# A change to a kernel

A Trainium2 kernel in Tile. Each change is traced through the code before it is run; then its result is given, and at the end why.

## The inputs

From the reference program:

~~~python
D_MODEL = 2048
BATCH = 1
SEQ = 256
DEPTH = 1
CHUNK = 64
Q_BLOCK = 128
SB_HEAD_DIM = 128
SB_WIDTH = D_MODEL // 4
SB_HEADS = SB_WIDTH // SB_HEAD_DIM
FOX_HEAD_DIM = 128
FOX_WIDTH = D_MODEL // 4
FOX_HEADS = FOX_WIDTH // FOX_HEAD_DIM
RWKV_HEAD_DIM = 64
RWKV_WIDTH = D_MODEL // 2
RWKV_HEADS = RWKV_WIDTH // RWKV_HEAD_DIM
DECAY_LORA = 64
AAA_LORA = 64
GATE_LORA = 160
RWKV_IN = 3 * RWKV_WIDTH + DECAY_LORA + AAA_LORA + GATE_LORA
N_BRANCHES = 3
N_IN = 3 * SB_WIDTH + 3 * FOX_WIDTH + FOX_HEADS + RWKV_IN + N_BRANCHES * D_MODEL
D_FF = 4 * D_MODEL
RMS_EPS = 1e-6
RWKV_GN_EPS = 64e-5
kernel_name = 'hybrid_sb_fox_rwkv7_block'
_drawn_inputs = setup_inputs
def setup_inputs(seed: int = 0) -> dict:
    key = jax.random.key(seed)
    ks = jax.random.split(key, 24)
    L, D = DEPTH, D_MODEL
    def nrm(k, shape, scale):
        return jax.random.normal(k, shape, jnp.float32) * scale
    return {
        'x': nrm(ks[0], (BATCH, SEQ, D), 1.0),
        'norm_mix_pre': 1.0 + nrm(ks[1], (L, D), 0.05),
        'norm_mix_post': 1.0 + nrm(ks[2], (L, D), 0.05),
        'norm_mlp_pre': 1.0 + nrm(ks[3], (L, D), 0.05),
        'norm_mlp_post': 1.0 + nrm(ks[4], (L, D), 0.05),
        'w_in': nrm(ks[5], (L, D, N_IN), D ** -0.5),
        'b_forget': 1.0 + nrm(ks[6], (L, FOX_HEADS), 0.5),
        'rwkv_mu': jax.random.uniform(ks[7], (L, RWKV_IN), jnp.float32),
        'rwkv_w0': nrm(ks[8], (L, RWKV_WIDTH), 0.5),
        'rwkv_w_up': nrm(ks[9], (L, DECAY_LORA, RWKV_WIDTH), 0.5 * DECAY_LORA ** -0.5),
        'rwkv_a0': nrm(ks[10], (L, RWKV_WIDTH), 0.1),
        'rwkv_a_up': nrm(ks[11], (L, AAA_LORA, RWKV_WIDTH), 0.5 * AAA_LORA ** -0.5),
        'rwkv_g_up': nrm(ks[12], (L, GATE_LORA, RWKV_WIDTH), GATE_LORA ** -0.5),
        'rwkv_k_k': 0.85 + nrm(ks[13], (L, RWKV_WIDTH), 0.05),
        'rwkv_k_a': 1.0 + nrm(ks[14], (L, RWKV_WIDTH), 0.05),
        'rwkv_r_k': nrm(ks[15], (L, RWKV_HEADS, RWKV_HEAD_DIM), 0.1),
        'rwkv_ln_w': 1.0 + nrm(ks[16], (L, RWKV_WIDTH), 0.05),
        'rwkv_ln_b': nrm(ks[17], (L, RWKV_WIDTH), 0.01),
        'w_branch_a': nrm(ks[18], (L, SB_WIDTH, D), SB_WIDTH ** -0.5),
        'w_branch_b': nrm(ks[19], (L, FOX_WIDTH, D), FOX_WIDTH ** -0.5),
        'w_branch_c': nrm(ks[20], (L, RWKV_WIDTH, D), RWKV_WIDTH ** -0.5),
        'w_out': nrm(ks[21], (L, D, D), D ** -0.5),
        'w_mlp_up': nrm(ks[22], (L, D, D_FF), D ** -0.5),
        'w_mlp_down': nrm(ks[23], (L, D_FF, D), D_FF ** -0.5),
    }
def setup_inputs(seed=0):
    import zlib
    import numpy as np
    out = dict(_drawn_inputs(seed))
    spreads = {}
    factors = {'rwkv_k_k': 52.361, 'rwkv_ln_w': 2.799, 'rwkv_ln_b': 25.048}
    for name, (base, spread) in spreads.items():
        noise = np.random.default_rng([zlib.crc32(name.encode()), seed]).standard_normal(out[name].shape)
        drawn = base * np.exp(spread * noise) if base else spread * noise
        out[name] = __import__('jax').numpy.asarray(drawn.astype(out[name].dtype))
    for name, factor in factors.items():
        out[name] = (out[name] * factor).astype(out[name].dtype)
    return out
~~~

## The kernel

This version passes the check below. Parts that the changes do not touch are left out, as marked.

~~~python
import itertools
import math
from contextlib import ExitStack
import numpy as np
import concourse.bass as bass
import concourse.tile as tile
from concourse import mybir
from concourse._compat import with_exitstack
F32 = mybir.dt.float32
F32R = mybir.dt.float32r
AF = mybir.ActivationFunctionType
ALU = mybir.AluOpType
AX = mybir.AxisListType
PSUM = bass.MemoryType.PSUM
T = 256
D = 2048
KT = 16
AHEAD = 1
SHARE = 0.82
HALF = 1024
EPS = 1e-6
CE = -0.5 * math.exp(-0.5)
GN_EPS = 64e-5
WARM = 6
ATT_SCALE = 128.0 ** -0.5
PC = {}
# ... lines 27 to 31 left out
NPAR = _c
MU_R, MU_K, MU_V, MU_X, MU_Y, MU_Z = 0, 8, 16, 24, 25, 26
CC = {}
# ... lines 35 to 39 left out
NCON = _c
NR = 384
@with_exitstack
def hybrid_block(ctx, tc, xt, x, gains, params, consts, lora, gup, wst, out):
    nc = tc.nc
    V, A, G, PE = nc.vector, nc.scalar, nc.gpsimd, nc.tensor
    cpool = ctx.enter_context(tc.tile_pool(name="cpool", bufs=1))
    wpool = ctx.enter_context(tc.tile_pool(name="wpool", bufs=1))
    pkpool = ctx.enter_context(tc.tile_pool(name="pkpool", bufs=1))
    tpool = ctx.enter_context(tc.tile_pool(name="tpool", bufs=1))
    pg = ctx.enter_context(tc.tile_pool(name="pg", bufs=1, space=PSUM))
    pm = ctx.enter_context(tc.tile_pool(name="pm", bufs=1, space=PSUM))
    uid = [0]
    def nm(s):
        uid[0] += 1
        return f"{s}_{uid[0]}"
    def gps():
        return pg.tile([128, 512], F32, tag="gps", name=nm("gps"), bufs=4)
    def mps():
        return pm.tile([128, 512], F32, tag="mps", name=nm("mps"), bufs=4)
    def pk():
        return pkpool.tile([128, 512], F32R, tag="pk", name=nm("pk"), bufs=24)
    def tmp(n=T):
        return tpool.tile([128, T], F32, tag="tmp", name=nm("tmp"), bufs=3)
    ident = cpool.tile([128, 128], F32, name="ident")
    par = cpool.tile([128, NPAR], F32, name="par")
    def C(name, r=slice(0, 128), lo=0, hi=None):
        c0, w = CC[name]
        hi = w if hi is None else hi
        if name == "ident":
            return ident[r, lo:hi]
        if c0 < NR + 128:
            return cr[r, c0 - 128 + lo:c0 - 128 + hi].bitcast(F32)
        return con[r, c0 - 128 - NR + lo:c0 - 128 - NR + hi]
    def CR(name):
        c0 = CC[name][0] - 128
        return cr[:, c0:c0 + 128]
    def twice(o, w, hi, lo):
        PE.matmul(o, w, hi, start=True, stop=False)
        PE.matmul(o, w, lo, start=False, stop=True)
    def P(name, i=0, r=slice(0, 128)):
        return par[r, PC[name] + i:PC[name] + i + 1]
    done = {}
    mix = [None]
    wait = [None]
    fin = [False]
    credit = [0.0]
    hold = [0.0]
    each, hooks = [], []
    def step():
        if mix[0] is None or fin[0] or (wait[0] is not None and wait[0] not in done):
            return False
        wait[0] = None
# ... lines 93 to 107 left out
    def tick(f=1.0):
        credit[0] = min(credit[0] + f * SHARE, 1.5)
        hold[0] -= f
        while hold[0] <= 0 and credit[0] > 0 and step():
            pass
        for f in each:
            f()
        if hooks:
            hooks.pop(0)()
# ... lines 117 to 123 left out
    def wraw(n=None):
        raw = wpool.tile([128, HALF], F32, tag="raw", name=nm("raw"), bufs=3)
        rawdma[0] = nc.sync.dma_start(out=raw, in_=wst[wpos[0] if n is None else n])
        if n is None:
            wpos[0] = jump.get(wpos[0], wpos[0] + 1)
        return raw
    home = [None]
    ahead, top = [AHEAD], [wst.shape[0]]
    def wsplit(raw, n=None, now=True):
        hl = home[0](n) if home[0] else None
        hi, lo = hl or (wpool.tile([128, HALF], F32R, tag=t, name=nm(t), bufs=3) for t in ("whi", "wlo"))
        A.activation(hi, raw, AF.Copy)
        wq.append((hi, lo))
        low = lambda: V.tensor_tensor(lo, raw, hi.bitcast(F32), ALU.subtract)
        return low() if now else low
    def wnext():
        while len(wq) < 1 + ahead[0] and wpos[0] < top[0]:
            n = wpos[0]
            wsplit(wraw(), n)
            if side:
                side.pop(0)()
        return wq.pop(0)
    def gemm(ps, hi, lo, pks, first, last, tick=lambda: None):
        n = len(pks)
        for i in range(n - 1 if last else n):
            PE.matmul(ps, hi[:, i * 128:i * 128 + 128], pks[i], start=first and i == 0, stop=False)
            if i == 5:
                tick()
        for i in range(n):
            PE.matmul(ps[:, 0:T], lo[:, i * 128:i * 128 + 128], pks[i][:, 0:T], start=False, stop=False)
        if last:
            PE.matmul(ps, hi[:, (n - 1) * 128:n * 128], pks[n - 1], start=False, stop=True)
        tick()
    def unit(pks):
        ps = gps()
        for h in range(2):
            hi, lo = wnext()
            gemm(ps, hi, lo, pks[8 * h:8 * h + 8], h == 0, h == 1, tick)
        return ps
    def tok(pks, lag=1, mid=()):
        ps = [gps(), gps()]
        n = len(pks)
        kept = []
        def prod(hl, k0, tt):
            for w, parts in ((hl[0], (0, T)), (hl[1], (0,))):
                for k in (k0, k0 + 1):
                    for part in parts:
                        c = part + tt * 128
                        PE.matmul(ps[tt], pks[k][:, c:c + 128], w[:, (k - k0) * 512:(k - k0) * 512 + 512],
                                  start=k == 0 and part == 0 and w is hl[0], stop=w is hl[1] and k == n - 1)
        for k0 in range(0, n, 2):
            hl = wnext()
            if k0 >= n - 2 * lag:
                prod(hl, k0, 0)
                kept.append((hl, k0))
                tick()
                continue
            for w, parts in ((hl[0], (0, T)), (hl[1], (0,))):
                for k in (k0, k0 + 1):
                    for tt in range(2):
                        for part in parts:
                            c = part + tt * 128
                            PE.matmul(ps[tt], pks[k][:, c:c + 128], w[:, (k - k0) * 512:(k - k0) * 512 + 512],
                                      start=k == 0 and part == 0 and w is hl[0], stop=False)
                    if w is hl[1] or k == k0:
                        tick(0.7 if w is hl[0] else 0.5)
        yield ps[0]
        for i, (hl, k0) in enumerate(kept):
            prod(hl, k0, 1)
            tick()
            if i < len(mid):
                mid[i]()
        yield ps[1]
    def evac(ps, dst):
        b = tmp()
        ins = A.activation(b, ps[:, T:2 * T], AF.Copy)
        V.tensor_tensor(dst, ps[:, 0:T], b, ALU.add)
        return ins
    def split(src, dst, scale=None):
        if scale is None:
            A.activation(dst[:, 0:T], src, AF.Copy)
            V.tensor_tensor(dst[:, T:], src, dst[:, 0:T].bitcast(F32), ALU.subtract)
        else:
            ins = A.activation(dst[:, 0:T], src, AF.Copy, scale=scale)
            V.scalar_tensor_tensor(dst[:, T:], src, scale, dst[:, 0:T].bitcast(F32), ALU.mult, ALU.subtract)
            return ins
    def rsqrt(y, m, t):
        A.activation(t, m, AF.Ln)
        A.activation(y, t, AF.Exp, scale=-0.5)
        V.tensor_tensor(t, y, y, ALU.mult)
        V.tensor_tensor(t, t, m, ALU.mult)
        V.tensor_scalar(t, t, -0.5, 1.5, ALU.mult, ALU.add)
        V.tensor_tensor(y, y, t, ALU.mult)
    p1 = ExitStack()
    rp = p1.enter_context(tc.tile_pool(name="rp", bufs=1))
    con = rp.tile([128, NCON - 128 - NR], F32, name="con")
    cr = rp.tile([128, NR], F32R, name="cr")
    def g1(w=T):
        return rp.tile([128, T], F32, tag="g1", name=nm("g1"), bufs=21)
    z = tmp()
    G.memset(z, 0.0)
    X0 = rp.tile([128, KT, T], F32, tag="SC", name="x0", bufs=1)
    A6 = rp.tile([128, 6, T], F32, tag="b6", name="a6", bufs=1)
    nc.scalar.dma_start(out=par, in_=params)
    dum = cpool.tile([128, 1], F32, name="dum")
    G.memset(dum, 0.0)
    A.activation(dum, dum, AF.Tanh)
    def xload(a, b):
        nc.sync.dma_start(out=X0[:, a:b, :], in_=xt[:, a:b, :])
    raws = {n: wpool.tile([128, HALF], F32, tag="raw", name=nm("raw"), bufs=3) for n in (0, 2)}
# ... lines 234 to 240 left out
    raws[3] = rp.tile([128, 2, 512], F32, tag="m", name="raw3", bufs=4).rearrange("p a b -> p (a b)")
# ... lines 242 to 244 left out
    cst = cpool.tile([128, 4], F32, name="cst")
# ... lines 246 to 249 left out
    omu = cpool.tile([128, 27], F32, name="omu")
    wah = cpool.tile([128, 24], F32, name="wah")
    oka = cpool.tile([128, 8], F32, name="oka")
# ... lines 253 to 259 left out
    behind = [None, None]
    def xsplit(k):
        if k < 6:
            u = rp.tile([128, 512], F32R, tag="BK", name=nm("xpk"), bufs=8)
        elif k < 11:
            u = rp.tile([128, 512], F32R, tag="AX", name=nm("xpk"), bufs=5)
        else:
            u = pk()
        behind[0] = split(X0[:, k, :], u, P("g1", k))
        xpk.append(u)
    def high(u, *ks):
        for k in ks:
            PE.matmul(qb[u], w[u, k // 8][0][:, k % 8 * 128:k % 8 * 128 + 128], xpk[k], start=k == 0, stop=False)
    def low(u, *ks):
        for k in ks:
            PE.matmul(qb[u][:, 0:T], w[u, k // 8][1][:, k % 8 * 128:k % 8 * 128 + 128], xpk[k][:, 0:T], start=False,
                      stop=k == 15)
    qb = [gps() for _ in range(2)]
    w = {(u, 0): [wpool.tile([128, HALF], F32R, tag=t, name=nm(t), bufs=3) for t in ("whi", "wlo")] for u in range(2)}
    def part(u, c, lo):
        c = slice(c, c + 512)
        hi, raw = w[u, 0][0][:, c], raws[2 * u][:, c]
        if lo:
            V.tensor_tensor(w[u, 0][1][:, c], raw, hi.bitcast(F32), ALU.subtract)
        else:
            A.activation(hi, raw, AF.Copy)
    def both(u, *ks):
        high(u, *ks)
        low(u, *ks)
# ... lines 289 to 307 left out
    def whole(n):
        later = wsplit(raws.pop(n), None, False)
        return wq.pop(), later
# ... lines 311 to 329 left out
    def const(dst, src):
        with tc.issue_after(rawdma[0].ins):
            nc.sync.dma_start(out=dst, in_=src)
    ones = rp.tile([128, NR], F32, tag="Pb", name="ones", bufs=1)
    def rounded():
        const(ident, consts[:, 0:128])
        A.activation(cr, ones, AF.Copy)
# ... lines 337 to 340 left out
    rstd = rp.tile([128, T], F32, tag="cs", name="rstd1", bufs=1)
    def square(i):
        xf = X0[:, 2 * i:2 * i + 2, :]
        b = 2 + 2 * (i % 2) if i else 0
        with tc.issue_after(behind[0].ins):
            A.activation(A6[:, b:b + 2, :], xf, AF.Square)
        if i:
            V.tensor_tensor(A6[:, 0:2, :], A6[:, 0:2, :], A6[:, b:b + 2, :], ALU.add)
    def norm():
        ps = mps()
        for i in range(2):
            PE.matmul(ps[:, 0:T], C("ones"), A6[:, i, :], start=i == 0, stop=i == 1)
        ms, t = tmp(), tmp()
        V.tensor_scalar(ms, ps[:, 0:T], 1.0 / D, EPS, ALU.mult, ALU.add)
        rsqrt(rstd, ms, t)
    upk = [pk() for _ in range(KT)]
    def normed(k):
        t = tmp()
        V.scalar_tensor_tensor(t, X0[:, k, :], P("g1", k), rstd, ALU.mult, ALU.mult)
        split(t, upk[k])
    col = rp.tile([128, T], F32, tag="lw", name="rstdt", bufs=1)
    def column():
        ps = mps()
        for tt in range(2):
            PE.matmul(ps[:, tt * 4:tt * 4 + 4], rstd[:, tt * 128:tt * 128 + 128], C("ident", lo=0, hi=4), start=True,
                      stop=True)
        V.tensor_copy(col[:, 0:8], ps[:, 0:8])
    qk = []
    def scaled(i):
        V.tensor_tensor(qk[i], qk[i], rstd, ALU.mult)
    todo = [lambda i=i: square(i) for i in range(8)] + [norm] + [lambda k=k: normed(k) for k in range(3)] + [column] +\
           [lambda k=k: normed(k) for k in range(3, 9)]
    for h, n in enumerate((0, 0, 4, 4, 1, 3, 4, 3)):
        ps = qb[h] if h < 2 else unit(xpk)
        qk.append(g1())
        behind[1] = evac(ps, qk[h])
        if h > 4:
            scaled(h)
# ... lines 379 to 381 left out
    def later(i):
        normed(9 + i)
        if i < 5:
            scaled(i)
    side.extend(lambda i=i: later(i) for i in range(7))
    done["sbq"], done["sbk"] = qk[:4], qk[4:]
    def sb_mix():
        yield ("need", "sb")
        q, k, v = done["sbq"], done["sbk"], done["sbv"]
        B = rp.tile([128, 2, 4, 384], F32, tag="SC", name="sbt", bufs=1)
        z, t = B[:, 0], B[:, 1]
        m0 = rp.tile([128, 4, 384], F32, tag="b6", name="sbm", bufs=1)
        zh, zl = [], []
        for h in range(4):
            ps = mps()
            PE.matmul(ps[:, 0:256], k[h][:, 0:128], q[h], start=True, stop=True)
            PE.matmul(ps[:, 256:384], k[h][:, 128:256], q[h][:, 128:256], start=True, stop=True)
            A.activation(z[:, h, :], ps[:, 0:384], AF.Copy, scale=ATT_SCALE)
            yield ("stage", 0.1, 0.0) if h == 1 else 0.1
        for hp in range(2):
# ... lines 402 to 406 left out
        A.activation(t, t, AF.Ln, bias=1.0)
# ... lines 408 to 415 left out
        for hp in range(2):
            hs = slice(2 * hp, 2 * hp + 2)
            for l in (zh, zl):
                l.append(rp.tile([128, 2, 384], F32R, tag="m", name=nm("zs"), bufs=4))
# ... lines 420 to 455 left out
    def fox_mix():
        yield ("need", "fox")
        q, k, v, f = done["foxq"], done["foxk"], done["foxv"], done["zz"]
        R = slice(32, 36)
        W = rp.tile([128, 16 * 256], F32, tag="SC", name="foxt", bufs=1)
        F6 = rp.tile([128, 6, T], F32, tag="b6", name="foxf", bufs=1)
# ... lines 462 to 464 left out
        lf, m0, one = F6[R, 0, :], F6[R, 1, :], F6[R, 2, :]
# ... lines 466 to 469 left out
        A.activation(lf, lf, AF.Ln, bias=1.0)
# ... lines 471 to 473 left out
        ls = rp.tile([128, 2, T], F32R, tag="m", name="ls", bufs=4)
        sel = cpool.tile([128, 4], F32R, name="sel")
# ... lines 476 to 480 left out
        for tt in range(2):
            PE.matmul(ps[:, tt * 4:tt * 4 + 4], lf[:, tt * 128:tt * 128 + 128], C("ident", R, 32, 36),
                      start=True, stop=True)
        sm = cpool.tile([128, 40], F32, name="foxsm")
        ct, mx, nm_, su, ri = (sm[:, 8 * i:8 * i + 8] for i in range(5))
# ... lines 486 to 508 left out
        for h in range(4):
            A.activation(w[:, h, 0:128], w[:, h, 0:128], AF.Exp, bias=nm_[:, h:h + 1], accum_out=su[:, h:h + 1])
            A.activation(w[:, h, 128:384], w[:, h, 128:384], AF.Exp, bias=nm_[:, 4 + h:5 + h],
                         accum_out=su[:, 4 + h:5 + h])
        yield ("stage", 0.1)
        V.reciprocal(ri, su)
        for h in range(4):
            V.tensor_scalar(w[:, h, 0:128], w[:, h, 0:128], ri[:, h:h + 1], None, ALU.mult)
            V.tensor_scalar(w[:, h, 128:384], w[:, h, 128:384], ri[:, 4 + h:5 + h], None, ALU.mult)
            yield ("stage" if h == 3 else "go", 0.4, 3)
        for hp in range(2):
            for h in (2 * hp, 2 * hp + 1):
# ... lines 521 to 523 left out
                A.activation(pT[:, h, :], ps[:, 0:384], AF.Copy)
            yield ("stage", 0.2)
        out = []
        for hp in range(2):
            for h in (2 * hp, 2 * hp + 1):
# ... lines 529 to 533 left out
                out.append(y)
            yield ("stage", 0.8)
        done["yb"] = out
    def shift(ps, i, dst, n=128):
        b, t = tmp(), tmp()
        zp = rp.tile([128, T + 1], F32, tag="zp", name=nm("zp"), bufs=2)
        G.memset(zp[:, 0:1], 0.0)
        A.activation(b[0:n], ps[0:n, T:2 * T], AF.Copy)
        V.tensor_tensor(t[0:n], ps[0:n, 0:T], b[0:n], ALU.add)
        A.activation(zp[0:n, 1:T + 1], t[0:n], AF.Copy, scale=P("mu", i, slice(0, n)))
        V.scalar_tensor_tensor(dst, t[0:n], omu[0:n, i:i + 1], zp[0:n, 0:T], ALU.mult, ALU.add)
    yc = [None] * 8
    def rwkv_lora():
        yield ("need", "lora")
        xl, sy, zz = done["zx"], done["zy"], done["zz"]
        A.activation(xl[0:64], xl[0:64], AF.Tanh)
        sz = zz[0:32]
        for s in (sy, sz):
            A.activation(s, s, AF.Tanh, scale=0.5)
            V.tensor_scalar(s, s, 0.5, 0.5, ALU.mult, ALU.add)
        A.activation(zz[32:64], sz, AF.Copy)
        xs = rp.tile([128, 2, T], F32R, name="xs")
        A.activation(xs[:, 0, :], xl, AF.Copy)
        V.tensor_tensor(xs[:, 1, :], xl, xs[:, 0, :].bitcast(F32), ALU.subtract)
        done["xl"], done["sy"], done["sz"] = xs, sy, zz
        yield 1.5
    def pair(tag="AX", bufs=5):
        return rp.tile([128, 2, T], F32R, tag=tag, name=nm("hl"), bufs=bufs)
    def heads(ps, hi, lo):
        twice(ps, CR("bones"), *(t.rearrange("p a b -> p (a b)") for t in (hi, lo)))
    def rwkv_half(hf):
        PR = range(4 * hf, 4 * hf + 4)
        xl, sy, sz = done["xl"], done["sy"], done["sz"]
        kn, kx = {}, {}
        B6 = rp.tile([128, 6, T], F32, tag="b6", name=nm("b6"), bufs=1)
        rin = [B6[:, i, :] for i in range(4)]
        lraw = rp.tile([128, 512], F32, tag="Ti", name=nm("lor"), bufs=1)
        with tc.issue_after(behind[1].ins):
            nc.scalar.dma_start(out=lraw, in_=lora[:, 512 * hf:512 * hf + 512])
        lor = [rp.tile([128, 512], F32R, tag=t, name=nm("lors"), bufs=1) for t in ("Pb", "rh")]
        hls = []
        for i2 in range(2):
            hi, lo = pair(), pair()
            for i, p in enumerate(PR[2 * i2:2 * i2 + 2]):
                yield ("need", f"k{p}")
                kx[p] = done[f"k{p}"]
                s = tmp()
                A.activation(s, kx[p], AF.Square, scale=P("kk", p))
                A.activation(hi[:, i, :], s, AF.Copy)
                V.tensor_tensor(lo[:, i, :], s, hi[:, i, :].bitcast(F32), ALU.subtract)
# ... lines 584 to 586 left out
        V.tensor_tensor(lor[1], lraw, lor[0].bitcast(F32), ALU.subtract)
        yield ("stage", 0.8, 3)
        pss = []
        for hi, lo in hls:
            pss.append(mps())
            heads(pss[-1], hi, lo)
        for i2, ps in enumerate(pss):
            ri = B6[:, 2 * i2:2 * i2 + 2, :]
            sc = B6[:, 4:6, :]
            sq = rp.tile([128, 2, T], F32, tag="AX", name=nm("sq"), bufs=5)
            V.tensor_scalar(sq, ps.rearrange("p (a b) -> p a b", a=2), 1e-24, None, ALU.max)
            A.activation(sc, sq, AF.Ln, scale=float(2.0 ** 20))
            A.activation(ri, sc, AF.Exp, scale=-0.5)
            yield 0.6
# ... lines 601 to 607 left out
        SC = rp.tile([128, 32, 128], F32, tag="SC", name=nm("SC"), bufs=1)
        At, Bt, Kt, Xt, bon = {}, {}, {}, {}, {}
        ecol = rp.tile([128, 4, 4], F32, tag="ecol", name=nm("ecol"), bufs=2)
        kps, low = {}, []
        def gates(i, p):
# ... lines 613 to 621 left out
            lw = rp.tile([128, T], F32, tag="lw", name=nm("lw"), bufs=1)
            c = rp.tile([128, T], F32, tag="cs", name=nm("cs"), bufs=1)
            th = rp.tile([128, T], F32, tag="tha", name=nm("tha"), bufs=1)
            em = rp.tile([128, T], F32, tag="em", name=nm("em"), bufs=1)
            ep = rp.tile([128, 4, 65], F32, tag="ep", name=nm("ep"), bufs=1)
# ... lines 627 to 639 left out
            kn[p] = rp.tile([128, T], F32, tag="kkr", name=nm("kkr"), bufs=1)
            V.scalar_tensor_tensor(kn[p], kx[p], P("kk", p), rin[i], ALU.mult, ALU.mult)
            V.scalar_tensor_tensor(th, th, 1.0, em, ALU.add, ALU.mult)
            At[p] = rp.tile([128, 4, 128], F32, tag="AX", name=nm("At"), bufs=5)
            Bt[p] = rp.tile([128, 4, 128], F32, tag="BK", name=nm("Bt"), bufs=8)
# ... lines 645 to 659 left out
        for i, p in enumerate(PR):
# ... lines 661 to 680 left out
            Kt[p] = rp.tile([128, 4, 128], F32, tag="BK", name=nm("Kt"), bufs=8)
# ... lines 682 to 691 left out
        for i, p in enumerate(PR):
            Xt[p] = rp.tile([128, 4, 128], F32, tag="AX", name=nm("Xt"), bufs=5)
# ... lines 694 to 698 left out
        U = rp.tile([64, 32, 32], F32, tag="b6", name=nm("U"), bufs=1)
        Ti = rp.tile([64, 32, 32], F32, tag="Ti", name=nm("Ti"), bufs=1)
        tp = rp.tile([64, T], F32, tag="kkr", name=nm("tp"), bufs=1)
# ... lines 702 to 716 left out
        TW = rp.tile([64, 32, 32], F32, tag="b6", name=nm("TW"), bufs=1)
# ... lines 718 to 740 left out
        Pb = rp.tile([128, 4, 128], F32, tag="Pb", name=nm("Pb"), bufs=1)
        G.memset(Pb, 0.0)
        y = {p: g1() for p in PR}
        HC = (slice(0, 64), slice(64, 128))
        for c in range(4):
# ... lines 746 to 748 left out
            if c:
                for i, p in enumerate(PR):
                    for hc in HC:
                        PE.matmul(psr[hc, co[i]], Bt[p][:, c, 0:64], Pb[:, i, hc], start=i == 0, stop=False,
                                  skip_group_check=True)
            for i, p in enumerate(PR):
                for h, hc in enumerate(HC):
                    PE.matmul(psr[hc, co[i]], SC[64:128, sls[i][h], 0:64], Xt[p][64:128, c, hc],
                              start=c == 0 and i == 0, stop=True, skip_group_check=True)
            rhs = rp.tile([64, 4, 128], F32, tag="rh", name=nm("rh"), bufs=1)
            for hc in HC:
                A.activation(rhs[:, :, hc], psr[hc, 0:T].rearrange("p (a b) -> p a b", a=4), AF.Copy)
            yield ("stage", 0.9, 1)
            pso = [mps(), mps()]
            for i in range(4):
                for h, hc in enumerate(HC):
                    PE.matmul(pso[i // 2][hc, co[i]], SC[0:64, sls[i][h], 0:64], rhs[:, i, hc], start=True, stop=True)
            for i, p in enumerate(PR):
                for hc in HC:
                    if i < 2:
                        V.tensor_copy(Xt[p][0:64, c, hc], pso[0][hc, co[i]])
                    else:
                        A.activation(Xt[p][0:64, c, hc], pso[1][hc, co[i]], AF.Copy)
            yield ("stage", 0.9, 1)
            psy = mps()
            if c:
                for i, p in enumerate(PR):
                    for hc in HC:
                        PE.matmul(psy[hc, co[i]], Pb[:, i, hc], Bt[p][:, c, 64:128], start=i == 0, stop=False,
                                  skip_group_check=True)
            if c < 3:
                psp = mps()
                for i, p in enumerate(PR):
                    for hc in HC:
                        PE.matmul(psp[hc, co[i]], Kt[p][:, c, hc], Xt[p][:, c, hc], start=True, stop=True)
            for i, p in enumerate(PR):
                for h, hc in enumerate(HC):
                    PE.matmul(psy[hc, co[i]], Xt[p][:, c, hc], SC[:, sls[i][h], 64:128],
                              start=c == 0 and i == 0, stop=True, skip_group_check=True)
            if c < 3:
                for hr in HC:
                    d, n = psp[hr, 0:T].rearrange("p (a b) -> p a b", a=4), Pb[hr, :, hr]
                    if c:
                        V.tensor_tensor(n, d, n, ALU.add)
                        d = n
                    V.tensor_tensor(n, d, ecol[hr, :, c:c + 1].to_broadcast([64, 4, 64]), ALU.mult)
            for i, p in enumerate(PR):
                A.activation(y[p][:, c * 64:c * 64 + 64], psy[:, co[i]], AF.Copy)
            yield ("stage", 1.5, 1.7)
        for i2 in range(2):
            gq = rp.tile([128, 3, 128], F32, tag="gup", name=nm("gup"), bufs=1)
            for i in range(2):
                cs = slice(128 * PR[2 * i2 + i], 128 * PR[2 * i2 + i] + 128)
                with tc.issue_after(behind[1].ins):
                    nc.scalar.dma_start(out=gq[:, i, :], in_=gup[0:128, cs])
                    nc.scalar.dma_start(out=gq[32 * i:32 * i + 32, 2, :], in_=gup[128:160, cs])
            B6 = rp.tile([128, 6, T], F32, tag="b6", name=nm("gn"), bufs=1)
            var, ri, sc = B6[:, 0:2, :], B6[:, 2:4, :], B6[:, 4:6, :]
            for i in range(2):
                A.activation(sc[:, i, :], y[PR[2 * i2 + i]], AF.Square)
            hi, lo = pair(), pair()
            A.activation(hi, sc, AF.Copy)
            V.tensor_tensor(lo, sc, hi.bitcast(F32), ALU.subtract)
            yield ("stage", 0.1, 2.5)
            ps = mps()
            heads(ps, hi, lo)
            psg = [mps(), mps()]
            for i in range(2):
                PE.matmul(psg[i][:, 0:T], gq[:, i, :], sy, start=True, stop=False)
            for i in range(2):
                r = slice(32 * i, 32 * i + 32)
                PE.matmul(psg[i][:, 0:T], gq[r, 2, :], sz[r], start=False, stop=True)
            A.activation(var, ps.rearrange("p (a b) -> p a b", a=2), AF.Identity, scale=1.0 / 64, bias=cst[:, 1:2])
            yield ("stage", 0.1, 0)
            rsqrt(ri, var, sc)
            yield 2.2
            for i in range(2):
                p = PR[2 * i2 + i]
                V.tensor_tensor(y[p], y[p], ri[:, i, :], ALU.mult)
                A.activation(y[p], y[p], AF.Identity, scale=P("lnw", p), bias=P("lnb", p))
                V.tensor_tensor(y[p], y[p], bon[p], ALU.add)
                V.tensor_tensor(y[p], psg[i][:, 0:T], y[p], ALU.mult)
                yc[p] = y[p]
                yield 1.1
    def mixers():
        yield from sb_mix()
        yield from fox_mix()
        yield from rwkv_lora()
        for hf in range(2):
            yield from rwkv_half(hf)
    mix[0] = mixers()
    def vtok(sb):
        vs = []
        for tt, ps in enumerate(tok(xpk if sb else upk)):
            v = rp.tile([128, 512], F32, tag="BK", name=nm("vtok"), bufs=8)
            if sb:
                A.activation(v, ps, AF.Copy, scale=col[:, 4 * tt:4 * tt + 1])
            else:
                A.activation(v, ps, AF.Copy)
            vs.append(v)
        return vs
    for br in ("sb", "fox"):
        for s in ("q", "k"):
            if br == "sb":
                continue
            lst = []
            for h in range(4):
# ... lines 856 to 859 left out
            done[br + s] = lst
        done[br + "v"] = vtok(br == "sb")
        done[br] = True
        for i, nme, n in ((0, "zx", 128), (1, "zy", 128)) if br == "fox" else ((2, "zz", 36),):
            ps = unit(upk)
            z = rp.tile([128, T], F32, tag="tha", name=nme, bufs=1) if i == 0 else \
                rp.tile([64 if n == 36 else n, T], F32, name=nme)
            shift(ps, MU_X + i, z[0:n], n)
            done[nme] = z
    done["lora"] = True
    for hf in range(2):
        for s, mo in (("k", MU_K), ("r", MU_R), ("v", MU_V)):
            for p in range(4 * hf, 4 * hf + 4):
                ps = unit(upk)
                d = g1()
# ... lines 875 to 879 left out
    def gate(tag="th", bufs=3):
        ths = []
        for ps in tok(upk):
            th = rp.tile([128, 512], F32, tag=tag, name=nm("th"), bufs=bufs)
            A.activation(th, ps, AF.Tanh, scale=0.5)
            ths.append(th)
        return ths
    def branch(ys, ths, m, first):
        for tt, ps in enumerate(tok(ys)):
            th = ths[tt]
            if first:
                V.scalar_tensor_tensor(m[:, tt, :], th, 1.0, ps, ALU.add, ALU.mult)
            else:
                V.scalar_tensor_tensor(th, th, 1.0, ps, ALU.add, ALU.mult)
                V.tensor_tensor(m[:, tt, :], m[:, tt, :], th, ALU.add)
    ms = []
    for g in range(4):
        m = rp.tile([128, 2, 512], F32, tag="m", name=nm("m"), bufs=4)
        branch(ya, gate(), m, True)
        branch(yb, gate(), m, False)
        ms.append(m)
    ycp = [None] * 8
    def cut():
        for p in range(8):
            if yc[p] is not None and ycp[p] is None:
                ycp[p] = pk()
                split(yc[p], ycp[p])
# ... lines 907 to 914 left out
    def turn(g, j):
        ps = mps()
        for i in range(2):
            for tt in range(2):
                c = 256 * i + 128 * tt
                PE.transpose(ps[:, c:c + 128], ms[g][:, tt, (j + i) * 128:(j + i) * 128 + 128], C("ident"))
        for i in range(2):
            mpk[4 * g + j + i] = pk()
            split(ps[:, T * i:T * i + T], mpk[4 * g + j + i], 0.5)
    for g in range(4):
        if g == 3:
            hooks.extend([lambda: None] * 12)
            for k in range(0, 12, 2):
                hooks.extend([lambda k=k: turn(k // 4, k % 4), lambda: None])
        branch(ycp, thc.pop(0) if thc else gate(), ms[g], False)
    hooks.extend([lambda: None] * 4 + [lambda: turn(3, 0), lambda: None, lambda: turn(3, 2)])
    wo = tok(mpk)
    lead = [next(wo)]
    p1.close()
    p2 = ctx.enter_context(tc.tile_pool(name="p2", bufs=1))
    po = ExitStack()
    op = po.enter_context(tc.tile_pool(name="op", bufs=1))
    def gain(n, tiles):
        t = [a if a.dtype == F32 else a.bitcast(F32) for a in tiles]
        return t, [lambda g=g: nc.sync.dma_start(out=t[g], in_=gains[n:n + 1, 512 * g:512 * g + 512]
                                                 .to_broadcast([128, 512])) for g in range(4)]
    def rstd_of(ss, eps, sums):
        if sums is None:
            sums = cpool.tile([128, 1], F32, name=nm("ssum"))
            V.tensor_reduce(sums, ss[:, 0:3], AX.X, ALU.add)
            V.tensor_scalar(sums, sums, 1.0 / D, eps, ALU.mult, ALU.add)
            return sums
        r = cpool.tile([128, 1], F32, name=nm("rs"))
        A.activation(r, ss[:, 3:4], AF.Identity, scale=1.0 / D, bias=sums)
        G.tensor_tensor(r, r, cst[:, 2:3], ALU.pow)
        return r
    g2, now = gain(0, [op.tile([128, 512], F32, name=nm("g2")) for _ in range(4)])
# ... lines 952 to 954 left out
    x1 = [p2.tile([128, D], F32, tag="x1", name=nm("x1"), bufs=2) for _ in range(2)]
    for c in range(0, D, 512):
        for tt in range(2):
# ... lines 958 to 960 left out
    mg = [p2.tile([128, D], F32, tag="y", name=nm("mg"), bufs=2) for _ in range(2)]
    def junk():
        return p2.tile([128, 512], F32, tag="junk", name=nm("junk"), bufs=2)
    def add_mixed(tt, c, w):
        V.scalar_tensor_tensor(x1[tt][:, c:c + w], mg[tt][:, c:c + w], r2[tt], x1[tt][:, c:c + w], ALU.mult, ALU.add)
    w0 = wst.shape[0] - 256 - 32
    def roomy(n):
        if n - w0 < 8 or (n - w0) % 12 < 3:
            return None
        return [op.tile([128, HALF], F32R, tag="kw", name=nm("kw"), bufs=18) for _ in range(2)]
    home[0], top[0] = roomy, w0 + 32
    upk2, uw, trs = [], [], {}
    def more(now=True):
        n = wpos[0]
        low = wsplit(wraw(), n, now)
        uw.append(wq.pop())
        return low
    def turn(tt, b):
        trs[tt, b] = mps()
        for i in range(4):
            PE.transpose(trs[tt, b][:, 128 * i:128 * i + 128],
                         x1[tt][:, 512 * b + 128 * i:512 * b + 128 * i + 128], C("ident"))
# ... lines 983 to 995 left out
    def early(*bs):
        for b in bs:
            turn(0, b)
        cut(0, *bs)
    def part(j, half, tt):
        for i in range(8):
            o, u = (t.rearrange("p (a t) -> p a t", a=2)[:, :, 128 * tt:128 * tt + 128] for t in (gp[j], upk2[8 * half + i]))
            PE.matmul(o, uw[2 * j + half][0][:, i * 128:i * 128 + 128], u, start=tt == half == i == 0,
                      stop=tt == half == 1 and i == 7, skip_group_check=True)
    def rest(j, half):
        for i in range(8):
            PE.matmul(gp[j][:, 0:T], uw[2 * j + half][1][:, i * 128:i * 128 + 128], upk2[8 * half + i][:, 0:T],
                      start=False, stop=False, skip_group_check=True)
    r2, sum2 = [], []
    ss2 = cpool.tile([128, 2, 4], F32, name="ss2")
# ... lines 1011 to 1018 left out
        for tt, ps in enumerate(itertools.chain(lead, wo) if g == 0 else tok(mpk, 6, mid) if g == 3 else tok(mpk)):
# ... lines 1020 to 1048 left out
    for _ in range(1 + AHEAD):
# ... lines 1050 to 1056 left out
    ss3 = cpool.tile([128, 2, 4], F32, name="ss3")
    SIZES = (3, 4, 4, 3)
    THREE = (18, 20, 21, 23, 24, 25, 26, 27)
    LAST = sum(SIZES)
    AF_ = {1: 0, 2: 1, 4: 2, 7: 3, 5: 4, 6: 5, 3: 6}
    work, posts, sums, hl = [], [], [], {}
# ... lines 1063 to 1079 left out
    def second(g, cg):
        return base + 64 * (g // 4) + 32 + 8 * cg + 2 * (g % 4)
    def braw(c0, d, n):
        i, j = int(n[0]) - 1, int(n[1]) - 1
        u = second(d, c0 // 512 + j)
        raw = p3.tile([128, HALF], F32, tag="raw2", name=nm("raw"), bufs=6)
        nc.sync.dma_start(out=raw.rearrange("p (r c) -> p r c", r=2),
                          in_=wst[u:u + 2, :, 512 * i:512 * i + 512].rearrange("r p c -> p r c"))
        return raw
    def parts(raw):
        wsplit(raw)
        return wq.pop()
    assert wpos[0] - base == 5 + AHEAD and len(wq) == 1 + AHEAD
    eps4, sum4 = [], []
    ss4 = cpool.tile([128, 2, 4], F32, name="ss4")
    ys = []
    hid, fmh, fml = {}, {}, {}
    squares = [(tt, c) for c in range(4) for tt in range(2)]
    def hidden(j, ps):
# ... lines 1099 to 1110 left out
        if j in (10, 11):
            e = cpool.tile([128, 2], F32, name=nm("eps4"))
# ... lines 1113 to 1117 left out
    def up(j):
        ps = [None]
        def run(hl, half):
            if half == 0:
                ps[0] = gps()
            gemm(ps[0], hl[0], hl[1], upk2[8 * half:8 * half + 8], half == 0, half == 1)
            if half:
                posts.append(lambda: hidden(j, ps[0]))
        n = base + 64 * (j // KT) + 2 * (j % KT)
        return [(lambda half=half: wq.pop(0) if wq else parts(wraw(n + half)), lambda hl, half=half: run(hl, half), 2)
                for half in range(2)]
    def forms(m):
        h = hid.pop(m)
        s = p3.tile([128, 4, 128], F32, tag="sfm", name=nm("sfm"), bufs=1)
        V.tensor_tensor(s[:, 0:2], h[:, 0:4:2], h[:, 3:4].to_broadcast([128, 2, 128]), ALU.subtract)
        V.tensor_tensor(s[:, 2], h[:, 0], s[:, 1], ALU.add)
        V.tensor_tensor(s[:, 3], s[:, 2], h[:, 1], ALU.subtract)
        hi, lo = fm(), fm()
        A.activation(hi[:, 0:3], h[:, 0:3], AF.Copy)
        A.activation(hi[:, 3:7], s, AF.Copy)
        V.tensor_tensor(lo[:, 0:3], h[:, 0:3], hi[:, 0:3].bitcast(F32), ALU.subtract)
        V.tensor_tensor(lo[:, 3:7], s, hi[:, 3:7].bitcast(F32), ALU.subtract)
        fmh[m], fml[m] = hi, lo
    def down(q, sb):
# ... lines 1142 to 1148 left out
            def add(a, b):
                V.tensor_tensor(R[d, a], R[d, a], R[d, b], ALU.add)
            def dma_add(a, b):
                G.dma_start(out=R[d, a], in_=R[d, b], accum_op=ALU.add)
# ... lines 1153 to 1163 left out
        def run(f, d, hl):
            if d == d0:
                Q[f] = gps() if f in (3, 7, 1) else mps()
            for i in range(2):
                a, b = fmh[2 * d + i][:, AF_[f], :], fml[2 * d + i][:, AF_[f], :]
                w, wl = (x[:, 512 * i:512 * i + 512] for x in hl)
                PE.matmul(Q[f], a, w, start=d == d0 and i == 0, stop=False)
                PE.matmul(Q[f], b, w, start=False, stop=False)
                PE.matmul(Q[f], a, wl, start=False, stop=d == dn and i == 1)
            if d == dn:
                post(f)
        def acc(y, p, op=ALU.add):
            sums.append(lambda: V.tensor_tensor(y, y, p, op))
        def first(y, p, op=ALU.add):
            if q == 0:
                sums.append(lambda: A.activation(y, p, AF.Copy, scale=1.0 if op == ALU.add else -1.0))
            else:
                acc(y, p, op)
# ... lines 1182 to 1201 left out
        def item(f, d):
            return (lambda: prep(f, d), lambda hl: run(f, d, hl), 0)
        return [{f: item(f, d) for f in range(1, 8)} for d in range(d0, dn + 1)]
    po.close()
    p3 = ctx.enter_context(tc.tile_pool(name="p3", bufs=1))
    def fm():
        return p3.tile([128, 7, 128], F32R, tag="fm", name=nm("fm"), bufs=16)
    def split3(m):
        h = hid.pop(m)
        for i in range(2):
            t = fm().rearrange("p a b -> p (a b)")[:, 0:512]
            src = h[:, 0:4:3] if i == 0 else h[:, 1:3]
            hi = t[:, 0:T].rearrange("p (s t) -> p s t", s=2)
            A.activation(hi, src, AF.Copy)
            V.tensor_tensor(t[:, T:].rearrange("p (s t) -> p s t", s=2), src, hi.bitcast(F32), ALU.subtract)
            hp[2 * m + i] = t
    def later(m):
        f = forms if m < 2 * LAST else split3
        return (None, lambda _: posts.append(lambda: f(m)), 0)
    def first3():
        wpos[0] = second(LAST, 0)
        for g in range(3):
            jump[second(LAST, g) + 2 * (16 - LAST) - 1] = second(LAST, g + 1)
        for _ in range(1 + AHEAD):
            wsplit(wraw())
# ... lines 1227 to 1231 left out
    def some(n):
        return [ups.pop(0) for _ in range(min(n, len(ups)))]
    def form(need=32):
        if room[0] == 0 or 128 - len(ups) < 4 * (made[0] + 1) or made[0] >= need:
            return []
        room[0] -= 1
        made[0] += 1
        return [later(made[0] - 1)]
# ... lines 1240 to 1243 left out
    ys.extend(p2.tile([128, D], F32, tag="y", name=nm("y"), bufs=2) for _ in range(2))
    left = len(ups)
    NUM = [4] * 28
# ... lines 1247 to 1249 left out
    last, count, free = [], 0, 0
    first = [sum(SIZES[:q]) for q in range(len(SIZES) + 1)]
    needs = [2 * (first[q] + d + 1) if sb == 0 else 2 * first[q + 1]
             for q in range(len(SIZES)) for sb in range(2) for d in range(SIZES[q])] + [32] * 3
    for q in range(len(SIZES)):
        for sb in range(2):
            for d, F in enumerate(down(q, sb)):
                assert made[0] >= needs[count]
                busy = d in (0, SIZES[q] - 1) and count
                need = needs[count + 2] if busy else 32
                work.extend([F[3], *some(1), *last])
# ... lines 1261 to 1275 left out
    side.extend(loads)
    def spare(n):
        if n < wst.shape[0] - 3:
            return None
        return [p3.tile([128, HALF], F32, tag="raw2", name=nm("kw"), bufs=6).bitcast(F32R) for _ in range(2)]
    home[0] = spare
    for g in range(4):
        gs = slice(512 * g, 512 * g + 512)
        for tt, ps in enumerate(tok(hp, 4 if g == 3 else 1)):
            yv = ys[tt][:, gs]
            V.tensor_tensor(yv, yv, ps, ALU.add)
            A.activation(junk(), yv, AF.Square, accum_out=ss4[:, tt, g:g + 1])
            if g == 3:
                r4 = rstd_of(ss4[:, tt, :], None, sum4[tt])
            V.tensor_tensor(yv, yv, g4[g], ALU.mult)
            if g == 2:
                sum4.append(rstd_of(ss4[:, tt, :], eps4[tt], None))
            if g == 3:
                for c, w in (0, 512), (512, 512), (1024, 512), (1536, 256), (1792, 256):
                    cs = slice(c, c + w)
                    V.scalar_tensor_tensor(x1[tt][:, cs], ys[tt][:, cs], r4, x1[tt][:, cs], ALU.mult, ALU.add)
                    (nc.scalar if c == 512 or w == 256 and c == 1536 else nc.sync).dma_start(
                        out=out[tt * 128:tt * 128 + 128, cs], in_=x1[tt][:, cs])
def _cols(w, c0, n=128):
    b = w[:, c0:c0 + n]
    k = b.shape[0] // 128
    b = b.reshape(k, 128, n).transpose(1, 0, 2).reshape(128, k * n)
    return [b[:, i:i + HALF] for i in range(0, k * n, HALF)]
def _stream(w_in, wa, wb, wc, wo, wu, wd):
    o = []
    def tcols(w, c0):
        for r in range(0, w.shape[0], 256):
            o.extend(_cols(w[r:r + 256], c0, 512))
    def cols(w, c0):
        o.extend(_cols(w, c0))
    for base in (0, 1536):
# ... lines 1312 to 1315 left out
        if base == 0:
# ... lines 1317 to 1321 left out
            cols(z, 0)
    for hf in range(2):
        for c0 in (4100, 3076, 5124):
            for p in range(4 * hf, 4 * hf + 4):
                cols(w_in, c0 + 128 * p)
    for g in range(0, D, 512):
# ... lines 1328 to 1344 left out
    same = (i[:, None] // 64 == i[None, :] // 64)
# ... lines 1346 to 1359 left out
    def col(v):
        return np.ascontiguousarray(v.reshape(-1, 128).T)
# ... lines 1362 to 1388 left out
def kernel(**inputs):
# ... lines 1390 to 1393 left out
    for name, a in _arrays(inputs).items():
        a = np.ascontiguousarray(a)
        arrays[f"in_{name}_dram"] = a
        args.append(nc.dram_tensor(f"in_{name}_dram", a.shape, mybir.dt.from_np(a.dtype),
                                   kind="ExternalInput").ap())
    args.append(nc.dram_tensor("out_0_dram", (T, D), F32, kind="ExternalOutput").ap())
# ... lines 1400 to 1405 left out
~~~

## The check

Each version is built for the chip and then run in the instruction-level simulator with its race detector on. The run must end, and the outputs must be finite and agree with the reference within bounds. A version can fail by a data race, a semaphore race, a deadlock, NaN or inf, wrong values, a read of memory that it has not written, or a refusal by the build. The simulator fills memory that was never written with NaN and refuses most reads of bytes that still belong to an earlier tile. Tile gives a tile its slot at its first write; tiles of one tag take their slots in the order in which the code first writes them, while other ready work may be reordered; a deadlock over slots is found when the kernel is built.

## Change 1, to the kernel above

~~~diff
--- before.py
+++ after.py
@@ -551,7 +551,8 @@
         for s in (sy, sz):
             A.activation(s, s, AF.Tanh, scale=0.5)
             V.tensor_scalar(s, s, 0.5, 0.5, ALU.mult, ALU.add)
-        A.activation(zz[32:64], sz, AF.Copy)
+        for i in range(1, 4):
+            A.activation(zz[32 * i:32 * i + 32], sz, AF.Copy)
         xs = rp.tile([128, 2, T], F32R, name="xs")
         A.activation(xs[:, 0, :], xl, AF.Copy)
         V.tensor_tensor(xs[:, 1, :], xl, xs[:, 0, :].bitcast(F32), ALU.subtract)
@@ -795,13 +796,14 @@
             for i, p in enumerate(PR):
                 A.activation(y[p][:, c * 64:c * 64 + 64], psy[:, co[i]], AF.Copy)
             yield ("stage", 1.5, 1.7)
+        gq = rp.tile([128, 5, 128], F32, tag="gup", name=nm("gup"), bufs=1)
+        with tc.issue_after(behind[1].ins):
+            nc.scalar.dma_start(out=gq[:, 0:4, :], in_=gup[0:128, 512 * hf:512 * hf + 512]
+                                .rearrange("p (a b) -> p a b", a=4))
+            for i in range(4):
+                nc.scalar.dma_start(out=gq[32 * i:32 * i + 32, 4, :],
+                                    in_=gup[128:160, 128 * PR[i]:128 * PR[i] + 128])
         for i2 in range(2):
-            gq = rp.tile([128, 3, 128], F32, tag="gup", name=nm("gup"), bufs=1)
-            for i in range(2):
-                cs = slice(128 * PR[2 * i2 + i], 128 * PR[2 * i2 + i] + 128)
-                with tc.issue_after(behind[1].ins):
-                    nc.scalar.dma_start(out=gq[:, i, :], in_=gup[0:128, cs])
-                    nc.scalar.dma_start(out=gq[32 * i:32 * i + 32, 2, :], in_=gup[128:160, cs])
             B6 = rp.tile([128, 6, T], F32, tag="b6", name=nm("gn"), bufs=1)
             var, ri, sc = B6[:, 0:2, :], B6[:, 2:4, :], B6[:, 4:6, :]
             for i in range(2):
@@ -812,12 +814,14 @@
             yield ("stage", 0.1, 2.5)
             ps = mps()
             heads(ps, hi, lo)
-            psg = [mps(), mps()]
-            for i in range(2):
-                PE.matmul(psg[i][:, 0:T], gq[:, i, :], sy, start=True, stop=False)
-            for i in range(2):
-                r = slice(32 * i, 32 * i + 32)
-                PE.matmul(psg[i][:, 0:T], gq[r, 2, :], sz[r], start=False, stop=True)
+            if i2 == 0:
+                banks = [mps(), mps()]
+                psg = [banks[i % 2][:, T * (i // 2):T * (i // 2) + T] for i in range(4)]
+                for i in range(4):
+                    PE.matmul(psg[i], gq[:, i, :], sy, start=i < 2, stop=False, skip_group_check=True)
+                for i in range(4):
+                    r = slice(32 * i, 32 * i + 32)
+                    PE.matmul(psg[i], gq[r, 4, :], sz[r], start=False, stop=i > 1, skip_group_check=True)
             A.activation(var, ps.rearrange("p (a b) -> p a b", a=2), AF.Identity, scale=1.0 / 64, bias=cst[:, 1:2])
             yield ("stage", 0.1, 0)
             rsqrt(ri, var, sc)
@@ -827,7 +831,7 @@
                 V.tensor_tensor(y[p], y[p], ri[:, i, :], ALU.mult)
                 A.activation(y[p], y[p], AF.Identity, scale=P("lnw", p), bias=P("lnb", p))
                 V.tensor_tensor(y[p], y[p], bon[p], ALU.add)
-                V.tensor_tensor(y[p], psg[i][:, 0:T], y[p], ALU.mult)
+                V.tensor_tensor(y[p], psg[2 * i2 + i], y[p], ALU.mult)
                 yc[p] = y[p]
                 yield 1.1
     def mixers():
@@ -863,7 +867,7 @@
         for i, nme, n in ((0, "zx", 128), (1, "zy", 128)) if br == "fox" else ((2, "zz", 36),):
             ps = unit(upk)
             z = rp.tile([128, T], F32, tag="tha", name=nme, bufs=1) if i == 0 else \
-                rp.tile([64 if n == 36 else n, T], F32, name=nme)
+                rp.tile([128, T], F32, name=nme)
             shift(ps, MU_X + i, z[0:n], n)
             done[nme] = z
     done["lora"] = True
~~~

### Trace

1. The hunks, in order.
- Hunk 1, `rwkv_lora`: one ScalarE copy of `sz` into `zz[32:64]` becomes three, into `zz[32:64]`, `zz[64:96]` and `zz[96:128]`.
- Hunk 2: `gq` (tag `gup`, bufs=1) leaves the `i2` loop and grows from [128,3,128] to [128,5,128]. It is loaded by one wide DMA and four 32-partition DMAs.
- Hunk 3: the gate matmuls are issued once, at `i2 == 0`. Four outputs `psg[0..3]` are packed into two `mps` tiles, with new start and stop flags and `skip_group_check`. Row ranges are `r` = 0:32, 32:64, 64:96, 96:128.
- Hunk 4: the final multiply reads `psg[2 * i2 + i]`.
- Hunk 5: tile `zz` grows from 64 to 128 partitions.

2. Hunks 1 and 5: is every row of `sz[r]` written before it is read? `shift(ps, MU_X + i, z[0:n], n)` with n=36 writes `zz[0:36]`. Inside `rwkv_lora`, `sz = zz[0:32]` gets the Tanh and the affine step, and the three copies fill rows 32:128. `done["sz"]` is set to `zz` itself, so in `rwkv_half` the slice `sz[r]` indexes the full tile, and all four ranges have a writer. Outputs start at partitions 32, 64 and 96, each a 32-partition block, SBUF to SBUF on ScalarE. `fox_mix` takes `f = done["zz"]` with `R = slice(32, 36)`. `mixers` finishes `fox_mix` before `rwkv_lora`, so those reads are traced ahead of the overwrite and Tile orders them. The space per partition stays T·4 = 1024 bytes.

3. Hunk 2, shapes. The wide DMA reads `gup[0:128, 512*hf:512*hf+512]` viewed as [128,4,128] into `gq[:, 0:4, :]`. Block i holds columns 512·hf+128·i. The old slice was 128·PR[i] = 128·(4hf+i), the same columns. The narrow DMAs write `gq[32i:32i+32, 4, :]` from `gup[128:160, 128*PR[i]:...]`; for hf=1, i=3 that is columns 896:1024, inside RWKV_WIDTH 1024. Together they cover partitions 0:128 of block 4. All are F32 to F32, so no cast is needed on the ACT queue. The tag grows from 1536 to 2560 bytes per partition. The total for `rp` cannot be formed, because several allocations lie in lines left out, so an overflow stays possible but unshown.

4. Slot of `gup`. With hf=0 the tile is last read by the eight matmuls at `i2 == 0`. The hf=1 tile is first written much later in code order, so it waits only on earlier work. The removed block carried the wait of the `i2=1` load on the `i2=0` matmuls, and that load no longer exists.

5. Hunk 3, layout. `banks[i % 2]` with column offset T·(i//2) gives:
- psg0: bank A, 0:256
- psg1: bank B, 0:256
- psg2: bank A, 256:512
- psg3: bank B, 256:512

Each `mps` tile is [128,512] F32, one 2 KiB bank, and each output is 256 columns wide, within one bank.

6. Written-bits. First loop, K=128, all 128 output partitions:
- i=0 has start: it clears bank A's bits, then writes and sets 0:256.
- i=1 does the same for bank B.
- i=2 has no start: columns 256:512 of A have clear bits, so it overwrites and sets them.
- i=3 does likewise in B.

This is the idiom that the Trainium skill, "PSUM — Partial Sum Buffer", gives as sound: start only on the first matmul in the bank, with groups on disjoint columns. In the second loop no matmul has start, so each adds onto set bits. psg[i] = gup[0:128]ᵀ·sy + gup[128:160]ᵀ·sz for pair PR[i]. The arithmetic matches the old form, and `stop` falls on the last matmul of each bank (i=2, i=3).

7. Hunk 4. For i2=0 the reads are psg0 and psg1 with p = PR[0], PR[1]; for i2=1 they are psg2 and psg3 with p = PR[2], PR[3]. `psg` persists from the first trip as a Python name. All eight matmuls are traced before any VectorE read, so Tile orders those reads behind the writes.

8. Slots of `mps` (bufs=4). At i2=0 the live tiles are `ps`, A and B, three in all. `ps` is released after `A.activation(var, ps...)`. At i2=1 a new `ps` makes three again, with A and B held until the last multiplies. Do other users of `mps` run in that window? `turn` takes one tile and frees it after `split`. When the mixer is driven to its end lies in lines left out (`step`, `drive`, `cut`). The printed lines show at most four live tiles, and no cycle over slots appears.

9. Neighbours on TensorE in the second loop. `gq[r, 4, :]` and `sz[r]` both start at partition 32·i, so these are K=32 matmuls on four distinct row tiles:
- i=0: rows 0:32 into bank A
- i=1: rows 32:64 into bank B
- i=2: rows 64:96 into bank A
- i=3: rows 96:128 into bank B

Start partitions 0/32/64/96 are the tile positions that the Trainium skill, "TensorE: Matmul & The Clock Gate", lists. It also says such row-tiled matmuls run concurrently, starting a few nanoseconds apart, so program order does not keep them out of each other's way. Do two row tiles share a bank? i=0 and i=2 both write bank A on all 128 partitions, so all four quadrants, with only i=1 between them. i=1 and i=3 both write bank B.

10. What separates i=0 from i=2? They write different columns of one tile and have no data dependency. The loop holds no wait and no `yield`, so no other engine's work is interposed. Tile gives two TensorE instructions queue order only, which does not suffice across row tiles. The Trainium skill, "PSUM — Partial Sum Buffer", states that different row tiles may not access one bank at once, that software must synchronise them, and that a different address in the same bank and quadrant still collides. `skip_group_check=True` concerns the accumulation group and adds no ordering. The old code had row tile 0 in `psg[0]` and row tile 32 in `psg[1]`, separate tiles and so separate banks. That separation is gone: two unordered writes from row tiles 0 and 64 meet in bank A.

11. Weighing. Initialisation, indices, written-bits and values close in steps 2, 3, 6 and 7. An SBUF overflow from the extra 1024 bytes, or a builder refusal of the packed groups or of the tile at partition 96, would come first, but neither is shown by the printed lines. The bank sharing of steps 9 and 10 is present on every schedule and is first met at hf=0, i2=0, at `PE.matmul(psg[i], gq[r, 4, :], sz[r], ...)` with i=2. The forecast is a PSUM bank conflict between row tiles, reported as a race.

Verdict before the run: it fails with a data race (chance of passing: 17 in 100).

### Result

The version failed with a data race.

~~~text
PsumBankConflict: PSUM bank conflict (core 0): PE WRITE(mps_802_4258) and the earlier PE WRITE(mps_802_4258) both use PSUM bank 6, partitions 0-31, and nothing orders them: the earlier instruction is PE instruction #2247 and engine PE is only synchronized with PE instructions through #2216. PSUM collision: two Tensor Engine matmuls from different row tiles (stationary operands at SBUF partitions 0 and 64, tiling mode 32x128) write the same PSUM bank quadrant (partitions 0-127 and 0-127) without ordering. The PE array runs different row tiles of one tiling mode concurrently; on trn2 this is NRT error 1004 (PSUM_COLLISION) at 4 or more fp32 columns per matmul and silently wrong sums at 1-2 columns.
Prior Instruction I-4264 :  PE Matmult wait:S[DMAHW7_49]>=80 out=[dt.float32@mps_802_4258_set:[[512, 128], [1, 256]]] in=[dt.float32@zz_915_set:[[256, 32], [1, 256]], dt.float32@gup_794_4216_set+512:[[640, 32], [1, 128]]] start_tensor_calc=False stop_tensor_calc=False tile_size=(32, 128) tile_position=(0, 0)  update:S[PE_49]++1
Current Instruction I-4266 :  PE Matmult wait:S[DMAHW2_49]>=96 out=[dt.float32@mps_802_4258_set+256:[[512, 128], [1, 256]]] in=[dt.float32@zz_915_set+16384:[[256, 32], [1, 256]], dt.float32@gup_794_4216_set+41472:[[640, 32], [1, 128]]] start_tensor_calc=False stop_tensor_calc=True tile_size=(32, 128) tile_position=(64, 0)  update:S[PE_49]++1
~~~

## Trying a fix

Steps 9 and 10 found this fault: row tiles 0 and 64, through `gq[r, 4, :]`, write `mps_802_4258` in bank 6 as I-4264 and I-4266. `i=1` and `i=3` clash alike in the other bank. Four row tiles need four banks, with `ps` read before the fourth is needed.

~~~diff
--- before.py
+++ after.py
@@ -815,13 +815,12 @@
             ps = mps()
             heads(ps, hi, lo)
+            A.activation(var, ps.rearrange("p (a b) -> p a b", a=2), AF.Identity, scale=1.0 / 64, bias=cst[:, 1:2])
             if i2 == 0:
-                banks = [mps(), mps()]
-                psg = [banks[i % 2][:, T * (i // 2):T * (i // 2) + T] for i in range(4)]
+                psg = [mps()[:, 0:T] for _ in range(4)]
                 for i in range(4):
-                    PE.matmul(psg[i], gq[:, i, :], sy, start=i < 2, stop=False, skip_group_check=True)
+                    PE.matmul(psg[i], gq[:, i, :], sy, start=True, stop=False)
                 for i in range(4):
                     r = slice(32 * i, 32 * i + 32)
-                    PE.matmul(psg[i], gq[r, 4, :], sz[r], start=False, stop=i > 1, skip_group_check=True)
-            A.activation(var, ps.rearrange("p (a b) -> p a b", a=2), AF.Identity, scale=1.0 / 64, bias=cst[:, 1:2])
+                    PE.matmul(psg[i], gq[r, 4, :], sz[r], start=False, stop=True)
             yield ("stage", 0.1, 0)
             rsqrt(ri, var, sc)
~~~

Each row tile now writes a bank of its own, and each bank opens with its own start. SBUF does not grow. The risk is the four `mps` slots: four gate tiles fill the tag, the last after `var` has read `ps`. The next `ps` at `i2=1` waits for the first multiplies, which need no new `mps` tile, so no cycle appears. Left-out users of `mps` and values beyond the stopped run remain the doubt. Chance of passing: 88 in 100.

The patched version passed the check.

The pass confirms that four separate banks clear both clashes, the reported one and that of outputs 1 and 3, and that the four `mps` slots bring no deadlock. The patch cures the fault and adds no wait between row tiles. The try's "Four row tiles need four banks" is stricter than the rule: a wait on the earlier matmul, or one row tile for both outputs of a bank, would also keep it. It gives up packing two outputs into a bank, and the four gate tiles fill the tag. The one load and the single issue stay, though no hunk was tested alone. The patched version was not run on a chip.

## Why change 1 failed

The rule is the one that step 10 cites, and the message agrees: different row tiles of one tiling mode may not write one bank and quadrant at once, even at disjoint columns, and software must order them. Before the change, row tiles 0 and 32 wrote two separate live `mps` tiles, so two banks.

A chip is harmed too: at 256 fp32 columns, an overlap raises error 1004.

The trace in hindsight. Steps 9 and 10 decided it and named the reported pair, row tiles 0 and 64 in the first gate tile.

Step 10's "The loop holds no wait" holds for the source lines; in the built instructions I-4264 waits on `S[DMAHW7_49]>=80` and I-4266 on `S[DMAHW2_49]>=96`. Both are DMA waits, likely for the `gq` blocks, and neither orders one matmul behind the other.

Steps 2 (`fox_mix`), 3 (space) and 8 (when the mixer is driven to its end) rested partly on left-out lines, and the name `drive` in step 8 appears in no printed line. The build of the failing version settles the doubts on space, slot deadlock, the packed groups and the tile at partition 96.

The patched version ran to the end with right values, which bears out the indices of steps 2, 3 and 7. It no longer packs two outputs into a bank, so the written-bits of step 6 in that layout were not run to the end. No second fault showed.

To carry over. When a change lets several matmuls write one PSUM bank, list each matmul's operand start partition beside its bank. Two K<128 matmuls from different row tiles of one tiling mode that write one bank and quadrant need separate PSUM tiles, one row tile for both, or a wait or an explicit drain between them, since disjoint columns and queue order do not separate them.
